# A change to a kernel

A Trainium2 kernel in Tile. Each change is traced through the code before it is run; then its result is given, and at the end why.

## The inputs

From the reference program:

~~~python
D_MODEL = 1024
BATCH = 1
SEQ = 2048
DEPTH = 2
DEC_BATCH = 1
DEC_SEQ = 512
PAST_LEN = 128
HEAD_DIM = 64
N_HEADS = D_MODEL // HEAD_DIM
N_KV_HEADS = N_HEADS // 4
GROUP = N_HEADS // N_KV_HEADS
ATTN_WIDTH = N_HEADS * HEAD_DIM
KV_WIDTH = N_KV_HEADS * HEAD_DIM
ATTN_IN_WIDTH = 2 * ATTN_WIDTH + 2 * KV_WIDTH
WINDOW = 128
BLOCK = 128
NUM_BUCKETS = 32
MAX_DISTANCE = 128
N_FGROUPS = 4
FGROUP_CH = D_MODEL // N_FGROUPS
FOURIER_WIDTH = D_MODEL
RMS_EPS = 1e-6
N_MIXERS = 2
N_ATTN_LAYERS = (DEPTH + 1) // 2
N_FOURIER_LAYERS = DEPTH // 2
kernel_name = "hybrid_window_gqa_fnet_encoder"
_drawn_inputs = setup_inputs
def setup_inputs(seed: int = 0) -> dict:
    key = jax.random.key(seed)
    ks = jax.random.split(key, 12)
    f32 = jnp.float32
    return {
        "x_prompt": jax.random.normal(ks[0], (BATCH, SEQ, D_MODEL), f32),
        "x_sample": jax.random.normal(ks[1], (DEC_BATCH, DEC_SEQ, D_MODEL), f32),
        "rel_bias": 0.5 * jax.random.normal(ks[2], (NUM_BUCKETS, N_HEADS), f32),
        "attn_norm": 1.0 + 0.02 * jax.random.normal(ks[3], (N_ATTN_LAYERS, D_MODEL), f32),
        "attn_w_in": jax.random.normal(ks[4], (N_ATTN_LAYERS, D_MODEL, ATTN_IN_WIDTH), f32) * D_MODEL ** -0.5,
        "attn_w_out": jax.random.normal(ks[5], (N_ATTN_LAYERS, ATTN_WIDTH, D_MODEL), f32) * ATTN_WIDTH ** -0.5,
        "attn_sink": 0.5 * jax.random.normal(ks[6], (N_ATTN_LAYERS, N_HEADS), f32),
        "fourier_norm": 1.0 + 0.02 * jax.random.normal(ks[7], (N_FOURIER_LAYERS, D_MODEL), f32),
        "fourier_w_gate": jax.random.normal(ks[8], (N_FOURIER_LAYERS, D_MODEL, FOURIER_WIDTH), f32) * D_MODEL ** -0.5,
        "fourier_w_out": jax.random.normal(ks[9], (N_FOURIER_LAYERS, FOURIER_WIDTH, D_MODEL), f32) * FOURIER_WIDTH ** -0.5,
        "final_norm": 1.0 + 0.02 * jax.random.normal(ks[10], (D_MODEL,), f32),
    }
def setup_inputs(seed=0):
    import zlib
    import numpy as np
    out = dict(_drawn_inputs(seed))
    spreads = {}
    factors = {'attn_norm': 8.0, 'attn_sink': 8.0, 'fourier_norm': 36.032, 'final_norm': 8.532}
    for name, (base, spread) in spreads.items():
        noise = np.random.default_rng([zlib.crc32(name.encode()), seed]).standard_normal(out[name].shape)
        drawn = base * np.exp(spread * noise) if base else spread * noise
        out[name] = __import__('jax').numpy.asarray(drawn.astype(out[name].dtype))
    for name, factor in factors.items():
        out[name] = (out[name] * factor).astype(out[name].dtype)
    return out
~~~

## The kernel

This version passes the check below. Parts that the changes do not touch are left out, as marked.

~~~python
import math
from collections import namedtuple
from contextlib import ExitStack
import concourse.bass as bass
from concourse import mybir
from concourse.masks import make_identity
from concourse._compat import with_exitstack
F32 = mybir.dt.float32
F32R = mybir.dt.float32r
BF16 = mybir.dt.bfloat16
I32 = mybir.dt.int32
AF = mybir.ActivationFunctionType
# ... lines 13 to 18 stand in the diff
SEQ = 2048
DEC = 512
T = SEQ + DEC
KD = D // P
# ... lines 23 to 27 left out
LINE = 512
LATE = (8, 9)
AGAIN = (0, 10, 11, 12)
CH = 512
CHUNKS = [(2048, SEQ, T), (0, 0, SEQ), (512, 0, SEQ), (1024, 0, SEQ), (1536, 0, SEQ)]
# ... lines 33 to 37 left out
):
    nc = tc.nc
    PE, ACT, DVE, POOL, SP = nc.tensor, nc.scalar, nc.vector, nc.gpsimd, nc.sync
    cpool = ctx.enter_context(tc.tile_pool(name="cpool", bufs=1))
    main = ctx.enter_context(tc.tile_pool(name="main", bufs=1))
    xp = ctx.enter_context(tc.tile_pool(name="xp", bufs=1))
    wstack = ctx.enter_context(ExitStack())
# ... lines 45 to 51 stand in the diff
    POOL.memset(mhalf, -0.5)
    g0s = cpool.tile([P, KD], F32, name="g0s")
    x1d = dram.tile([T, D], F32, name="x1d")
    s2d = [dram.tile([n, D], F32, name=f"s2d{i}") for i, n in enumerate((SEQ, DEC))]
# ... lines 56 to 64 left out
    def bank(name):
        if turning:
            return two_banks(name)[:, 0]
        return banks[-1].tile([P, 512], F32, tag="bank", name=name)
    turning = []
    def two_banks(name):
        return turning[0].tile([P, 2, 512], F32, tag="two", name=name)
# ... lines 72 to 87 left out
        return main.tile(shape, dtype, align_bytes=LINE, tag="hT", bufs=8, name=name)
    def inv_rms(ss, n, name, place=lambda ins: None):
        inv = main.tile([P, 8], F32, tag="inv", bufs=2, name=name)
# ... lines 91 to 93 left out
    def matmul3(out, a, b, start, stop, more=False, behind=None):
        for i, j in ((0, 0), (0, 1), (1, 0)):
            ins = pe(PE.matmul(out, a[i], b[j], start=start and i + j == 0, stop=stop and i == 1, skip_group_check=more))
            after(ins, behind)
        return ins
    def fetch_w(n, name, late=None):
        w32 = stage[late is not None or n > 19 or n in (6, 7, 18, 19)](f"w32{name}")
        load = SP.dma_start(w32, w_in[n] if n < 20 else w_out[(n - 20) // 4, (n - 20) % 4])
        if late:
            after(load, late)
        last_fetch[0] = load
        return w32
    def load_w(c, n, name, lo_engine=None, late=None, w32=None):
# ... lines 107 to 126 left out
        if late or n not in LATE + AGAIN:
# ... lines 128 to 130 left out
    def after(ins, anchor):
        if anchor is not None:
            tc.add_manual_dep(ins.ins, anchor.ins.name, ISSUE, reason="issue order")
    def seq(engine, ins):
        after(ins, chain.get(engine))
        chain[engine] = ins
        return ins
    def pe(ins):
        return seq(PE, ins) if PE in chain else ins
# ... lines 140 to 146 stand in the diff
                tok, lo_t, hi_t = CHUNKS[c]
                nt = min(640, hi_t - tok) // P
                ss = main.tile([P, 8], F32, tag="ss", bufs=2, name=f"ss{c}")
                xs = []
                def one(i):
# ... lines 152 to 157 left out
                    while len(xs) < min(nt, i + (2 if c > 1 else 1)):
                        t = len(xs)
                        xs.append(xtile([P, D], F32, f"xs{c}_{t}"))
                        after(SP.dma_start(xs[t], x[tok + t * P : tok + (t + 1) * P, :]), last_exp[0] or last_x[0])
# ... lines 162 to 181 stand in the diff
                n = min(640, hi_t - tok)
                hs, halo = [], []
                for k in range(KD):
                    if invb is None:
# ... lines 186 to 204 left out
                    if n > CH:
# ... lines 206 to 210 left out
                        )
# ... lines 212 to 221 stand in the diff
                    turned = PE.transpose(gp, g0r, ident[:KD, :KD])
                    after(turned, warm)
                elif i > WARM // 2:
                    after(warm, turned)
            spread_g = DVE.tensor_copy(g0s, gp)
            last_u, last_inv = [None, None], [None]
# ... lines 228 to 251 left out
            def bias_rows():
# ... lines 253 to 259 left out
                ohr = ap.tile([33, 512], F32R, tag="tmp", bufs=2, name="ohr")
# ... lines 261 to 267 stand in the diff
                DVE.tensor_copy(brow, bp[:NH])
                POOL.dma_start(rowd, brow)
                sk = ap.tile([P, NH], F32, tag="sk", name="sk")
# ... lines 271 to 279 stand in the diff
            kall = ap.tile([P, 4, 2, 768], F32R, align_bytes=LINE, name="kwin")
            kwin = [kall[:, g] for g in range(4)]
            vblk = {}
            last_exp, last_evac, last_mul, last_lo = [None], [None], [None], [None]
            def scaled(ps, invb, name):
                if invb is not None:
                    DVE.tensor_tensor(ps, ps, invb[:, :CH], ALU.mult)
                return ps
            def kv_proj(c, hs, halo, norms=None, early=None):
# ... lines 289 to 305 left out
                wk = early or [load_w(c, 8 + t, f"k{c}_{t}", DVE) for t in range(2)]
                def wslice(w, k, c0, n):
                    hi, lo = w[k // 4]
                    ks = slice((k % 4) * 256 + c0, (k % 4) * 256 + c0 + n)
# ... lines 310 to 321 stand in the diff
                    ACT.copy(kh, ps)
                wv = []
                if norms is not None:
                    wv.append(load_w(c, 10, f"v{c}_0", DVE))
                    steps = norms()
# ... lines 327 to 331 left out
                else:
                    for t in range(2):
                        evac_k(t, kps[t], n, own0 + P)
                wv += [load_w(c, 10 + t, f"v{c}_{t}", DVE) for t in range(len(wv), 2)]
                blocks = [(hs, own0 + i * P, (tok + own0) // P + i) for i in range(n // P)]
                if halo:
# ... lines 338 to 351 stand in the diff
                        sc = 0.5
                        if inv is not None:
                            sc = ap.tile([P, 1], F32, tag="vsc", bufs=2, name=f"vsc{c}_{b}")
                            after(DVE.tensor_scalar(sc, inv[:, i : i + 1], 0.5, None, ALU.mult), last_low[0])
                        ACT.activation(v[:, :, 0, :], vp, AF.Copy, scale=sc)
                        DVE.scalar_tensor_tensor(v[:, :, 1, :], vp, sc, f32(v[:, :, 0, :]), ALU.mult, ALU.subtract)
                        vblk[b] = v
                if norms is not None:
# ... lines 360 to 411 stand in the diff
                st = {}
                def start(behind=None):
                    bt = ap.tile([P, 2, 386], F32, tag="bias", bufs=2, name=f"b{c}_{p}")
                    load = SP.dma_start(
# ... lines 416 to 423 left out
                def sinks():
# ... lines 425 to 429 left out
                    elif not c:
                        after(ends, last_inv[0])
                def span(b):
                    gb = tok // P + b
# ... lines 434 to 459 stand in the diff
                        scale=1.0, scalar=3.0e38, op0=ALU.add, op1=ALU.min, accum_out=s[:, 386:387],
                    ))
                def exps(b, j):
                    e0, e1 = edges(b)
                    s = st[b, j]
                    last_exp[0] = seq(ACT, ACT.activation(
                        s[:, e0:e1], s[:, e0:e1], AF.Exp, bias=s[:, 386:387], scale=-1.0, accum_out=s[:, 387:388]
                    ))
                def divide(b, j, act):
# ... lines 469 to 476 left out
                    else:
                        seq(DVE, DVE.tensor_scalar(s[:, ks], s[:, ks], den, None, ALU.mult, ALU.add, accum_out=s[:, 386:387]))
                def transp(b, second):
                    gb, k0, k1 = span(b)
# ... lines 481 to 490 stand in the diff
                                rows = slice(64 * h, 64 * h + 64)
                                pe(PE.transpose(
                                    ps[h][:, kb, j, :], ss[j][rows, 1 + kb * P : 1 + (kb + 1) * P], ident[rows, rows]
# ... lines 494 to 533 stand in the diff
                        up = seq(ACT, ACT.copy(hi, o))
                        low = eng.tensor_tensor(lo, o, f32(hi), ALU.subtract)
                        if eng is DVE:
# ... lines 537 to 540 left out
                def width(b):
                    gb, k0, k1 = span(b)
                    return k1 - k0
# ... lines 544 to 563 stand in the diff
                    if place is None:
                        place = main.tile([P, 512], F32, tag="xr", bufs=3, name=f"xr{c}_{half}_{i}")
                    load = load_q.dma_start(place, x[tok + i * P : tok + (i + 1) * P, half * 512 : half * 512 + 512])
# ... lines 567 to 571 left out
                    t = ap.tile([P, 6, 512], F32, align_bytes=LINE, tag="pt", bufs=1, name=f"xrl{c}")
# ... lines 573 to 575 left out
                def evac(half):
                    if inner and half == 0:
                        places()
                    for i in range(4):
                        if inner:
# ... lines 581 to 597 stand in the diff
                    cs = slice(i * 256, i * 256 + 256)
                    after(POOL.tensor_tensor(out[:, cs], a[:, cs], b[:, cs], op), last_lo[0])
            def gate_sums(k):
                rows = []
                def load():
                    for r in (2 * k, 2 * k + 1):
                        t = xtile([P, 2, 512], F32, f"w32g{r}")
                        src = w_gate[:, r // 2, :, (r % 2) * 512 : (r % 2) * 512 + 512]
                        after(SP.dma_start(t, src.rearrange("h p c -> p h c")), last_exp[0])
                        rows.append(t)
# ... lines 608 to 625 left out
                def load():
                    for r in (k, k + 4):
                        t = xtile([P, 2, 512], F32, f"w32e{r}")
                        src = w_fout[:, r // 2, :, (r % 2) * 512 : (r % 2) * 512 + 512]
                        after(SP.dma_start(t, src.rearrange("h p c -> p h c")), last_exp[0])
                        rows.append(t)
# ... lines 632 to 639 left out
                def split(dst, row, half):
                    src = rows[row][:, half]
                    t = xtile([P, 2, 512], F32R, f"e{k}_{row}{half}")
                    seq(ACT, ACT.copy(t[:, 0], src))
                    pieces(t[:, 1], src, f32(t[:, 0]), ALU.subtract)
                    stores.append((f32(dst), f32(t)))
# ... lines 646 to 697 left out
            for c in range(len(CHUNKS)):
# ... lines 699 to 704 left out
                if c:
                    invb0 = kv_proj(c, hs, halo)
                else:
                    invb0 = kv_proj(c, hs, halo, first_norms, early)
                rowd, sk = bias
# ... lines 710 to 737 stand in the diff
                        if i == 24:
                            norm_steps = stats(c + 1)
# ... lines 740 to 746 stand in the diff
                        AHEAD[i]()
                    if c == 0 and i % 8 == 3 and 1 <= i // 8 < 3:
                        load_w(0, LATE[i // 8 - 1], f"late{i // 8}", late=last_exp[0])
                for n in range(17):
                    new = (at[n // 2], 2 * (n % 2)) if n < 16 else None
                    old = (at[(n - 1) // 2], 2 * ((n - 1) % 2)) if n else None
                    order = older = ()
                    if new:
                        order = sorted((new[1], new[1] + 1), key=new[0].width)
# ... lines 756 to 824 stand in the diff
                        op[i]()
                        op[i] = lambda: None
                tail = op
            return tail
# ... lines 829 to 835 stand in the diff
                return fp.tile(shape, dtype, align_bytes=LINE, tag="L", bufs=20, name=name)
            def right(shape, dtype, name):
                return zp.tile(shape, dtype, align_bytes=LINE, tag="R", bufs=16, name=name)
# ... lines 839 to 841 left out
            def split(t, src, lo_engine=DVE, place=lambda key, ins: ins):
                place("act", ACT.copy(t[:, 0], src))
                for cs in (slice(0, 256), slice(256, 512)) if lo_engine is POOL else (slice(0, 512),):
                    place("dve", lo_engine.tensor_tensor(t[:, 1, cs], src[:, cs], f32(t[:, 0, cs]), ALU.subtract))
                return t[:, 0], t[:, 1]
# ... lines 847 to 883 left out
                def __init__(self, n, ts):
                    self.n, self.ts, self.x, self.ps, self.A, self.F, self.S = n, ts, [None, None], {}, {}, {}, {}
                    self.zs = [None, None]
                def load(self, i, queue=SP):
                    t = self.ts[i]
                    self.x[i] = xtile([P, D], F32, f"x1_{t}")
                    queue.dma_start(self.x[i], x1d[t * P : (t + 1) * P, :])
# ... lines 891 to 926 left out
                def parts(self, i):
                    self.S[i] = split(left([P, 2, 512], F32R, f"S{i}_{self.n}"), self.F[i])
# ... lines 929 to 989 left out
            def gates(pr, hooks):
# ... lines 991 to 993 left out
                X = psum2.tile([P, 512], F32, tag="acc", name=f"X{n}")
# ... lines 995 to 998 left out
                    th = main.tile([P, 512], F32, tag="xr", bufs=3, name=f"gt{pr.ts[i]}_{half}")
# ... lines 1000 to 1084 left out
            for i, s in enumerate(tail):
# ... lines 1086 to 1090 left out
                if i in (8, 10):
                    pairs[1].norms((8, 10).index(i) ^ 1)
                if 1 <= i < 9:
                    w, k = split_steps[i - 1]
# ... lines 1095 to 1100 stand in the diff
            def turns1(pr):
# ... lines 1102 to 1161 left out
            gfb = fp.tile([P, D], F32, tag="gb", bufs=1, name="gfb")
# ... lines 1163 to 1242 left out
                def scaled():
                    ins = placed("dve", DVE.scalar_tensor_tensor(x2, x2, inv[:, 0:1], gfb, ALU.mult, ALU.mult))
                    after(ins, last_b[0])
                    after(SP.dma_start(out_rows(r), x2), last_read[0])
# ... lines 1247 to 1274 left out
            class Outs:
                def __init__(self, k1, us):
                    self.n, self.us, self.ps, self.A, self.F, self.S, self.x2 = k1, us, {}, {}, {}, {}, None
                def load(self):
                    self.x2 = [residual(r) for u, r in self.us]
# ... lines 1280 to 1320 left out
                def rest(self):
                    self.halve(3)
                    self.own(1, 1)
                def products(self, hooks, last=False):
# ... lines 1325 to 1347 left out
                    X = psum2.tile([P, 512], F32, tag="acc", name=f"Xo{self.n}")
# ... lines 1349 to 1362 left out
                    else:
                        ya, yb = zt("ya"), zt("yb")
                        weighed = DVE.tensor_tensor(ya, xa, gfb, ALU.mult)
# ... lines 1366 to 1398 left out
                    inv = main.tile([P, 8], F32, tag="inv", bufs=2, name="invl")
# ... lines 1400 to 1443 left out
                def get():
                    s2s.extend(gated(name, r, place) for r, place in zip(tiles, s2_places))
# ... lines 1446 to 1508 left out
            A, S = ALU.add, ALU.subtract
# ... lines 1510 to 1521 left out
            turning.append(es.enter_context(tc.tile_pool(name="psum4", bufs=2, space=PSUM, reuse_waits="tile")))
# ... lines 1523 to 1560 left out
                t = main.tile([P, 512], F32, tag="xr", bufs=3, name=name)
# ... lines 1562 to 1635 left out
    half, exact = 16, 8
# ... lines 1637 to 1646 left out
    def parts(a):
        m, e = np.frexp(a)
        hi = np.ldexp(np.round(m * 4096.0) / 4096.0, e)
        return hi.astype(np.float32), (a - hi).astype(np.float32)
# ... lines 1651 to 1657 left out
    for k1 in range(9):
        th = 2.0 * np.pi * ((n2 * (k1 + 16 * k2)) % SEQ) / SEQ
        cs, sn = parts(np.cos(th)), parts(np.sin(th))
# ... lines 1661 to 1706 left out
~~~

## The check

Each version is built for the chip and then run in the instruction-level simulator with its race detector on. The run must end, and the outputs must be finite and agree with the reference within bounds. A version can fail by a data race, a semaphore race, a deadlock, NaN or inf, wrong values, a read of memory that it has not written, or a refusal by the build. The simulator fills memory that was never written with NaN and refuses most reads of bytes that still belong to an earlier tile. Tile gives a tile its slot at its first write; tiles of one tag take their slots in the order in which the code first writes them, while other ready work may be reordered; a deadlock over slots is found when the kernel is built.

## Change 1, to the kernel above

~~~diff
--- before.py
+++ after.py
@@ -13,6 +13,7 @@
 ALU = mybir.AluOpType
 PSUM = bass.MemoryType.PSUM
 ISSUE = mybir.DependencyInfo(mybir.DependencyClass.NoSync, mybir.DependencyReason.DATA)
+DONE = mybir.DependencyInfo(mybir.DependencyClass.Sync, mybir.DependencyReason.DATA)
 DRAM = bass.MemoryType.DRAM
 P = 128
 D = 1024
@@ -45,7 +46,9 @@
     wp = wstack.enter_context(tc.tile_pool(name="wp", bufs=1, side="right"))
     dram = ctx.enter_context(tc.tile_pool(name="dram", bufs=1, space=DRAM))
     pstack = ctx.enter_context(ExitStack())
-    banks = [pstack.enter_context(tc.tile_pool(name="psum", bufs=4, space=PSUM))]
+    banks = []
+    pj = pstack.enter_context(tc.tile_pool(name="psum", bufs=1, space=PSUM)).tile([P, 4, 512], F32, name="pj")
+    spt = pstack.enter_context(tc.tile_pool(name="spsum", bufs=1, space=PSUM)).tile([P, 4, 512], F32, name="spt")
     ident = cpool.tile([P, P], F32, name="ident")
     make_identity(nc, ident)
     mhalf = cpool.tile([P, 8], F32, name="mhalf")
@@ -140,7 +143,6 @@
     def attention_phase():
         with ExitStack() as es:
             ap = es.enter_context(tc.tile_pool(name="attn", bufs=1))
-            spsum = es.enter_context(tc.tile_pool(name="spsum", bufs=1, space=PSUM))
             stage.append(lambda name: wp.tile([P, D], F32, align_bytes=LINE, tag="uT", bufs=8, name=name))
             stage.append(lambda name: xtile([P, D], F32, name))
             def stats(c):
@@ -162,20 +164,29 @@
                 return [lambda i=i: one(i) for i in range(nt + 1)] + [
                     lambda: inv_rms(ss, nt, f"inv{c}", lambda ins: seq(DVE, ins) if c > 1 else None)
                 ]
-            def spread(c, inv, place=None):
+            def spread_halves(c, inv):
                 tok, lo_t, hi_t = CHUNKS[c]
                 nt = min(640, hi_t - tok) // P
-                if c:
-                    invb = ap.tile([P, 640], F32, tag="invb", name=f"invb{c}")
-                else:
-                    invb = main.tile([P, 512], F32, tag="xr", bufs=3, name=f"invb{c}")
-                step = 3 if place is None else 4
-                for i0 in range(0, nt, step):
-                    m = min(step, nt - i0)
-                    ps = spt[3 - i0 // 3][:, 2:386] if place is None else place
-                    for i in range(m):
-                        PE.transpose(ps[:, i * P : (i + 1) * P], inv[:, i0 + i : i0 + i + 1].to_broadcast([P, P]), ident)
-                    last_inv[0] = ACT.copy(invb[:, i0 * P : (i0 + m) * P], ps[:, : m * P])
+                invb = ap.tile([P, 640], F32, tag="invb", name=f"invb{c}")
+                for i in range(nt):
+                    for h in range(2):
+                        rows = slice(64 * h, 64 * h + 64)
+                        pe(PE.transpose(
+                            spt[:, 2 + h, i * 64 : i * 64 + 64], inv[rows, i : i + 1].to_broadcast([64, P]), ident[rows, rows]
+                        ))
+                by_half = invb.rearrange("p (i h q) -> p h i q", h=2, q=64)
+                for h in range(2):
+                    last_inv[0] = ACT.copy(
+                        by_half[:, h, :nt], spt[:, 2 + h, : nt * 64].rearrange("p (i q) -> p i q", q=64)
+                    )
+                return invb
+            def spread(c, inv, place):
+                tok, lo_t, hi_t = CHUNKS[c]
+                nt = min(640, hi_t - tok) // P
+                invb = main.tile([P, 512], F32, tag="xr", bufs=3, name=f"invb{c}")
+                for i in range(nt):
+                    PE.transpose(place[:, i * P : (i + 1) * P], inv[:, i : i + 1].to_broadcast([P, P]), ident)
+                last_inv[0] = ACT.copy(invb[:, : nt * P], place[:, : nt * P])
                 return invb
             def make_h(c, invb, between={}):
                 tok, lo_t, hi_t = CHUNKS[c]
@@ -212,10 +223,10 @@
                         halo.append((hl[:, k % 4, 0], hl[:, k % 4, 1]))
                 return hs, halo
             idle = nc.const_aps.tensor(1.0, [P, 512], BF16)
-            ps = bank("idle")
+            ps = pj[:, 3]
             g0r = ap.tile([KD, P], F32, tag="tmp", bufs=2, name="g0r")
             ACT.dma_start(g0r, g0.rearrange("(k p) -> k p", p=P))
-            gp = bank("g0t")[:, :KD]
+            gp = pj[:, 2, :KD]
             for i in range(WARM):
                 warm = PE.matmul(ps, idle[:, :P], idle, start=True, stop=True)
                 if i == WARM // 2:
@@ -261,7 +272,7 @@
                 POOL.tensor_copy(ohr, oh)
                 after(ACT.copy(rbs[:, 0], rb), last_h[0])
                 after(DVE.tensor_tensor(rbs[:, 1], rb, f32(rbs[:, 0]), ALU.subtract), last_h[1])
-                bp = bank("bp")
+                bp = pj[:, 0]
                 for part in range(2):
                     PE.matmul(bp[:NH], rbs[:, part], ohr, start=not part, stop=part == 1)
                 brow = ap.tile([NH, 512], F32, tag="tmp", bufs=2, name="brow")
@@ -271,9 +282,6 @@
                 after(SP.dma_start(sk, bass.AP(sink.tensor, sink.offset, [[0, P], [1, NH]])), last_x[0])
                 DVE.tensor_scalar(sk, sk, -1.0, None, ALU.mult)
                 return rowd, sk
-            spt = []
-            for i in range(4):
-                spt.append(spsum.tile([P, 512], F32, name=f"spt{i}"))
             def zeros(s):
                 for cs in (slice(0, 2), slice(386, 388)):
                     DVE.memset(s[:, cs], 0.0)
@@ -310,12 +318,12 @@
                     return hi[:, ks], lo[:, ks]
                 def cols(h, c0, n):
                     return h[0][:, c0 : c0 + n], h[1][:, c0 : c0 + n]
-                kps = [spt[1 + t][:, :n] for t in range(2)]
+                kps = [(pj if c else spt)[:, 1 + t, :n] for t in range(2)]
                 for k in range(KD):
                     for t in range(2):
                         matmul3(kps[t], wslice(wk, k, t * P, P), cols(hs[k], own0, n), k == 0, k == KD - 1)
                 if halo:
-                    ps = spt[3][:, :256]
+                    ps = pj[:, 3, :256]
                     for k in range(KD):
                         matmul3(ps, halo[k], wslice(wk, k, 0, 256), k == 0, k == KD - 1)
                     kh = ap.tile([P, 256], F32, tag="tmp", bufs=2, name=f"kh{c}")
@@ -338,14 +346,15 @@
                     blocks.append((halo, 0, tok // P + 4))
                 for i0 in range(0, len(blocks), 4):
                     group = blocks[i0 : i0 + 4]
-                    ps = [bank(f"vp{c}_{i0}_{i}")[:, :256] for i in range(1 if norms else 0, len(group))]
                     if norms:
-                        ps.insert(0, spt[3][:, :256])
+                        ps = [spt[:, 3, :256]] + [pj[:, i, :256] for i in range(1, 4)]
+                    else:
+                        ps = [spt[:, i, :256] for i in range(4)] if not i0 else [pj[:, 2, :256]]
                     for k in range(KD):
                         for i, (src, c0, b) in enumerate(group):
                             matmul3(ps[i], cols(src[k], c0, P), wslice(wv, k, 0, 256), k == 0, k == KD - 1)
                         if norms is not None and k == 4:
-                            invb = spread(c, inv, spt[0])
+                            invb = spread(c, inv, spt[:, 0])
                     for i, (src, c0, b) in enumerate(group):
                         v = ap.tile([P, 4, 2, HD], F32R, align_bytes=LINE, tag="v", bufs=6, name=f"v{c}_{b}")
                         vp = ps[i].rearrange("p (g d) -> p g d", g=4)
@@ -360,52 +369,67 @@
                     for t in range(2):
                         evac_k(t, kps[t], n, own0 + P)
                 if halo:
-                    pt = spt[0][:, :256]
+                    pt = pj[:, 3, :256]
                     for t in range(2):
                         PE.transpose(pt[:, t * P : t * P + P], kh[:, t * P : t * P + P], ident)
                         evac_k(t, pt[:, t * P : t * P + P], P, CH + P)
-                for t in range(4):
-                    zeros(spt[t])
+                for t in range(2):
+                    zeros(spt[:, t])
                 return invb
-            def qg_proj(c, p, hs, res, invb=None):
-                steps = []
+            class Product:
+                def __init__(self, place, left, right):
+                    self.ps, self.left, self.right, self.done, self.last = place, left, right, 0, [None, None]
+                def parts(self, k, rows):
+                    a, b = self.left(k), self.right(k)
+                    return [t[rows] for t in a], [t[rows] for t in b]
+                def flags(self):
+                    self.done += 1
+                    return {"start": self.done == 1, "stop": self.done == 6 * KD, "skip_group_check": True}
+                def whole(self, k):
+                    first = self.done == 0
+                    self.done += 6
+                    matmul3(self.ps, self.left(k), self.right(k), first, self.done == 6 * KD, True)
+            def beside(*pairs):
+                for upper, lower in pairs:
+                    both = []
+                    for h, unit in enumerate((upper, lower)):
+                        if unit is not None:
+                            both.append((unit[0], h) + unit[0].parts(unit[1], slice(64 * h, 64 * h + 64)))
+                    for i, j in ((0, 0), (0, 1), (1, 0)):
+                        for out, h, a, b in both:
+                            ordered(out.last, h, pe(PE.matmul(out.ps, a[i], b[j], **out.flags())))
+            def ordered(last, h, ins):
+                if last[1 - h] is not None:
+                    tc.add_manual_dep(ins.ins, last[1 - h].ins.name, DONE, reason="other rows of a bank")
+                    last[1 - h] = None
+                last[h] = ins
+            def qg_proj(c, i, hs, res, invb=None):
+                p, which = i // 2, "qg"[i % 2]
+                n = 12 + p if i % 2 else p
                 st = {}
                 def fetch():
-                    for which, n in (("q", p), ("g", 12 + p)):
-                        st["w32" + which] = fetch_w(n, f"{which}{c}_{p}")
+                    st["w32"] = fetch_w(n, f"{which}{c}_{p}")
                 def load():
-                    for which, n in (("q", p), ("g", 12 + p)):
-                        st[which] = load_w(c, n, f"{which}{c}_{p}", None if p else DVE, w32=st.get("w32" + which))
-                def mm(which, k):
-                    if k == 0:
-                        st["ps" + which] = bank(f"{which}p{c}_{p}")
+                    st["w"] = load_w(c, n, f"{which}{c}_{p}", None if p else DVE, w32=st.get("w32"))
+                def left(k):
                     ks = slice(k * P, (k + 1) * P)
-                    w = st[which]
-                    matmul3(st["ps" + which], (w[0][:, ks], w[1][:, ks]), hs[k], k == 0, k == KD - 1)
+                    return [t[:, ks] for t in st["w"]]
+                out = Product(pj[:, i % 4], left, lambda k: hs[k])
                 def evac_q():
-                    ps = scaled(st["psq"], invb, f"q{p}")
+                    ps = scaled(out.ps, invb, f"q{p}")
                     qab = ap.tile([P, 2, CH], F32R, align_bytes=LINE, tag="qab", bufs=2, name=f"qab{c}_{p}")
                     seq(ACT, ACT.activation(qab[:, 0], ps, AF.Copy, scale=-0.125))
                     lo = DVE.scalar_tensor_tensor(qab[:, 1], ps, -0.125, f32(qab[:, 0]), ALU.mult, ALU.subtract)
                     seq(DVE, lo)
                     res["q"] = qab
                 def evac_g():
-                    ps = scaled(st["psg"], invb, f"g{p}")
+                    ps = scaled(out.ps, invb, f"g{p}")
                     th = ap.tile([P, CH], F32, tag="tmp", bufs=2, name=f"th{c}_{p}")
                     seq(ACT, ACT.activation(th, ps, AF.Tanh, scale=0.5))
                     s = ap.tile([P, CH], F32, tag="s", bufs=2, name=f"s{c}_{p}")
                     seq(DVE, DVE.scalar_tensor_tensor(s, th, 1.0, ps, ALU.add, ALU.mult))
                     res["s"] = s
-                def one(which, evac, k):
-                    mm(which, k)
-                    if k == KD - 1:
-                        if c == p == 0 and which == "g":
-                            late.append(evac)
-                        else:
-                            evac()
-                for which, evac in (("q", evac_q), ("g", evac_g)):
-                    steps += [lambda which=which, evac=evac, k=k: one(which, evac, k) for k in range(KD)]
-                return fetch, load, steps
+                return fetch, load, out, evac_g if i % 2 else evac_q
             def attention(c, p, res, uTs):
                 tok, lo_t, hi_t = CHUNKS[c]
                 g = p // 2
@@ -434,26 +458,24 @@
                     k0 = 1 if tok + b * P == lo_t else 0
                     k1 = 2 if tok + (b + 1) * P == hi_t else 3
                     return gb, k0, k1
-                def scores(b, banks):
+                def scores(b):
                     gb, k0, k1 = span(b)
                     for i, (qp, kp) in enumerate(((0, 0), (0, 1), (1, 0))):
                         for j in range(2):
                             rows = slice(64 * j, 64 * j + 64)
                             pe(PE.matmul(
-                                banks[j][:, 2 + k0 * P : 2 + k1 * P],
+                                spt[:, j, 2 + k0 * P : 2 + k1 * P],
                                 res["q"][rows, qp, b * P : (b + 1) * P],
                                 kwin[g][rows, kp, b * P + k0 * P : b * P + k1 * P],
                                 start=i == 0,
                                 stop=i == 2,
                             ))
-                    for j in range(2):
-                        st["ps", b, j] = banks[j]
                 def edges(b):
                     gb, k0, k1 = span(b)
                     return (1 + k0 * P, 386) if k1 == 3 else (0, 1 + k1 * P)
                 def biased(b, j):
                     e0, e1 = edges(b)
-                    ps = st.pop(("ps", b, j))
+                    ps = spt[:, j]
                     s = st[b, j] = ap.tile([P, 388], F32, tag="S", bufs=5, name=f"S{c}_{p}_{b}_{j}")
                     seq(DVE, DVE.tensor_tensor_reduce(
                         out=s[:, e0:e1], in0=ps[:, 1 + e0 : 1 + e1], in1=st["bias"][:, j, 386 - e1 : 386 - e0][:, ::-1],
@@ -481,10 +503,7 @@
                     ss = [st.pop((b, j)) for j in range(2)]
                     if not second:
                         st["pts"] = ap.tile([P, 2, 2, 3, 2, P], F32R, align_bytes=LINE, tag="pt", bufs=1, name=f"pts{c}_{p}_{b}")
-                    ps = [bank(f"pt{c}_{p}_{b}_{h}")[:, :384] for h in range(2 - second)]
-                    if second:
-                        ps.append(spt[0][:, 2:386])
-                    ps = st["pt", b] = [t.rearrange("p (k j q) -> p k j q", k=3, j=2) for t in ps]
+                    ps = [spt[:, 2 + h, :384].rearrange("p (k j q) -> p k j q", k=3, j=2) for h in range(2)]
                     for j in range(2):
                         for kb in range(k0, k1):
                             for h in range(2):
@@ -494,40 +513,54 @@
                                 ))
                 def parts(b):
                     gb, k0, k1 = span(b)
-                    for h, ps in enumerate(st.pop(("pt", b))):
+                    for h in range(2):
+                        ps = spt[:, 2 + h, :384].rearrange("p (k j q) -> p k j q", k=3, j=2)
                         hi, lo = (st["pts"][:, i, b % 2, k0:k1, :, 64 * h : 64 * h + 64] for i in range(2))
                         seq(ACT, ACT.copy(hi, ps[:, k0:k1]))
                         seq(DVE, DVE.tensor_tensor(lo, ps[:, k0:k1], f32(hi), ALU.subtract))
-                def av(b):
-                    gb, k0, k1 = span(b)[0], span(b)[1], span(b + 1)[2]
+                def av(b, places):
                     pts = st.pop("pts")
-                    out = st["av"] = bank(f"av{c}_{p}_{b}")
-                    by_b = out.rearrange("p (b c) -> p b c", b=2)
-                    todo = [(gb, slice(1, 4, 2), by_b), (gb + 1, slice(2, 5, 2), by_b)]
-                    if k0 == 0:
-                        todo.append((gb - 1, 0, out[:, :256]))
-                    if k1 == 3:
-                        todo.append((gb + 2, 5, out[:, 256:]))
-                    for n, (kb, at, to) in enumerate(todo):
-                        v = vblk[kb][:, g].rearrange("p a d -> p (a d)")
-                        for part in range(2):
-                            pt = pts[:, part].rearrange("p b k h q -> p (b k) (h q)")[:, at]
-                            pe(PE.matmul(
-                                to, v, pt, start=n == part == 0, stop=part == 1 and n in (1, len(todo) - 1),
-                                skip_group_check=n > 1,
-                            ))
+                    st["av"] = places
+                    products, last = [], [[None, None], [None, None]]
+                    for i in range(2):
+                        gb, k0, k1 = span(b + i)
+                        for kb in range(k0, k1):
+                            v = vblk[gb - 1 + kb][:, g].rearrange("p a d -> p (a d)")
+                            for part in range(2):
+                                pt = pts[:, part, i, kb].rearrange("p h q -> p (h q)")
+                                products.append((i, v, pt))
+                    by_block = [[m for m in products if m[0] == i] for i in range(2)]
+                    def half(swap):
+                        todo = by_block[::-1] if swap else by_block
+                        for n in range(max(map(len, todo))):
+                            for h in range(2):
+                                if n < len(todo[h]):
+                                    i, v, pt = todo[h][n]
+                                    rows = slice(64 * h, 64 * h + 64)
+                                    ordered(last[i], h, pe(PE.matmul(
+                                        places[i][:, :256], v[rows], pt[rows], start=not swap and n == 0,
+                                        stop=swap and n == len(todo[h]) - 1, skip_group_check=True,
+                                    )))
+                    return lambda: half(False), lambda: half(True)
                 def out_evac(b):
-                    ps = st.pop("av").rearrange("p (b h q) -> p b h q", b=2, h=2)
+                    places = st.pop("av")
                     t2 = ap.tile([64, 2, 2, P], F32, tag="t2", bufs=1, name=f"t2{c}_{p}_{b}")
-                    last_evac[0] = seq(ACT, ACT.copy(t2, ps[64:128]))
+                    if isinstance(places, list):
+                        groups = [(slice(i, i + 1), t[:, None, :256]) for i, t in enumerate(places)]
+                    else:
+                        groups = [(slice(0, 2), places.whole[:, :, :256])]
+                    groups = [(at, t.rearrange("p b (h q) -> p b h q", h=2)) for at, t in groups]
+                    for at, ps in groups:
+                        last_evac[0] = seq(ACT, ACT.copy(t2[:, at], ps[64:128]))
                     cs = slice(b * P, (b + 2) * P)
                     uT = st["uT"]
                     if p == 7 and b == 2:
-                        o, eng = ps[:, :, 0], DVE
+                        o, eng = groups[0][1][:, :, 0], DVE
                     else:
                         o, eng = ap.tile([P, 2, P], F32, tag="o", bufs=2, name=f"o{c}_{p}_{b}"), POOL
-                    for j in range(2):
-                        seq(DVE, DVE.tensor_tensor(o[64 * j : 64 * j + 64], ps[0:64, :, j], t2[:, :, j], ALU.add))
+                    for at, ps in groups:
+                        for j in range(2):
+                            seq(DVE, DVE.tensor_tensor(o[64 * j : 64 * j + 64, at], ps[0:64, :, j], t2[:, at, j], ALU.add))
                     s, hi, lo = (t.rearrange("p (b q) -> p b q", b=2) for t in (res["s"][:, cs], uT[:, 0, cs], uT[:, 1, cs]))
                     eng.tensor_tensor(o, o, s, ALU.mult)
                     def split():
@@ -544,20 +577,21 @@
                 return start, sinks, width, scores, biased, exps, divide, transp, parts, av, out_evac
             def out_proj(c, uTs):
                 tok = CHUNKS[c][0]
-                steps = []
                 st = {}
-                def mm(half, k, tiles):
-                    if k == 0 and 3 in tiles:
-                        own = [bank(f"op{c}_{half}_{i}") for i in range(3 if half else 1)]
-                        st["ps"] = own + spt[:1] if half else spt[1:] + own
-                    if k % 2 == 0 and 3 in tiles:
-                        st["w", k // 2] = load_w(c, 20 + half * 4 + k // 2, f"o{c}_{half}_{k}")
-                    hi, lo = st["w", k // 2]
-                    ws = slice((k % 2) * 512, (k % 2) * 512 + 512)
+                def load(half, m):
+                    st[half, m] = load_w(c, 20 + half * 4 + m, f"o{c}_{half}_{2 * m}")
+                def product(half, i):
+                    def left(k):
+                        return [t[:, i * P : (i + 1) * P] for t in uTs[k]]
+                    def right(k):
+                        return [t[:, (k % 2) * 512 : (k % 2) * 512 + 512] for t in st[half, k // 2]]
+                    return Product(spt[:, i] if half else pj[:, (3, 2, 1, 0)[i]], left, right)
+                outs = [[product(half, i) for i in range(4)] for half in range(2)]
+                def mm(half, k, tiles=range(4)):
+                    if half and k % 2 == 0:
+                        load(half, k // 2)
                     for i in tiles:
-                        cs = slice(i * P, (i + 1) * P)
-                        a = (uTs[k][0][:, cs], uTs[k][1][:, cs])
-                        matmul3(st["ps"][i], a, (hi[:, ws], lo[:, ws]), k == 0, k == KD - 1)
+                        outs[half][i].whole(k)
                 inner = c < len(CHUNKS) - 1
                 load_q, store_q = SP if inner else POOL, POOL
                 def residual(half, i, place=None):
@@ -581,17 +615,25 @@
                             xt = ahead[half, i]
                         else:
                             xt = residual(half, i, res_tile.pop(0) if res_tile and i == 3 else None)
-                        DVE.tensor_tensor(xt, xt, st["ps"][i], ALU.add)
+                        DVE.tensor_tensor(xt, xt, outs[half][i].ps, ALU.add)
                         store = store_q.dma_start(x1d[tok + i * P : tok + (i + 1) * P, half * 512 : half * 512 + 512], xt)
                         if inner and half:
                             after(store, last_mul[0])
-                steps += [lambda k=k: mm(0, k, (3,)) for k in range(6)]
-                steps += [lambda k=k: mm(0, k, range(3)) for k in range(6)]
-                steps += [lambda k=k: mm(0, k, range(4)) for k in range(6, KD)]
-                steps.append(lambda: evac(0))
-                steps += [lambda k=k: mm(1, k, range(4)) for k in range(KD)]
+                def rest():
+                    for k in (3, 4, 5, 6):
+                        outs[0][0].whole(k)
+                    for i in (1, 2):
+                        outs[0][i].whole(6)
+                    mm(0, 7)
+                steps = [rest, lambda: evac(0)]
+                steps += [lambda k=k: mm(1, k) for k in range(KD)]
                 steps.append(lambda: evac(1))
-                return steps
+                return load, outs[0], steps
+            class Both:
+                def __init__(self, whole):
+                    self.whole = whole
+                def __getitem__(self, i):
+                    return self.whole[:, i]
             Heads = namedtuple("Heads", "start sinks width scores biased exps divide transp parts av out_evac")
             def pieces(out, a, b, op):
                 for i in range(2):
@@ -710,28 +752,38 @@
                 uTs = []
                 res = [{} for p in range(8)]
                 at = [Heads(*attention(c, p, res[p], uTs)) for p in range(8)]
-                fetches, loads, work = [], [], []
-                for p in range(8):
-                    fetch, load, steps = qg_proj(c, p, hs, res[p], invb0)
-                    fetches.append(fetch)
-                    loads.append(load)
-                    work += steps
+                fetches, loads, o, evacs = zip(*(qg_proj(c, i, hs, res[i // 2], invb0) for i in range(16)))
+                load_op, op_tiles, op = out_proj(c, uTs)
+                loads += tuple(lambda m=m: load_op(0, m) for m in range(4))
                 loads[0]()
+                loads[1]()
                 at[0].start()
                 at[0].sinks()
-                ahead_n = 16 if c == 0 else 12
                 chain.pop(PE, None)
-                for s in work[:8]:
-                    s()
-                loads[1]()
-                for s in work[8:ahead_n]:
-                    s()
-                m = 15 * KD - ahead_n
-                quota = [m * (i + 1) // 27 - m * i // 27 for i in range(27)] + [4, 4]
-                assert sum(quota) == len(work) - ahead_n
-                work = work[ahead_n:]
-                op = out_proj(c, uTs)
-                split = None
+                for k in range(KD):
+                    o[0].whole(k)
+                evacs[0]()
+                loads[2]()
+                loads[3]()
+                loads[4]()
+                for k in range(4):
+                    o[1].whole(k)
+                four = range(4)
+                def fills(n):
+                    t0, t1, t2, t3 = op_tiles
+                    if n < 14:
+                        x, y, z = (o + (t3,))[n + 1 : n + 4]
+                        return [((y, k), (x, 4 + k)) for k in four], [((y, 4 + k), (z, k)) for k in four]
+                    if n == 14:
+                        return [((t3, k), (o[15], 4 + k)) for k in four], [
+                            ((t3, 4), (t2, 0)), ((t3, 5), (t2, 1)), ((t2, 0), (t3, 4)), ((t2, 1), (t3, 5)),
+                        ]
+                    if n == 15:
+                        return [((t2, 2 + k), (t1, k)) for k in four], [((t1, k), (t2, 2 + k)) for k in four]
+                    return [((t1, 4), (t0, 0)), ((t1, 5), (t0, 1))], [
+                        ((t0, 0), (t1, 4)), ((t0, 1), (t1, 5)), ((t0, 2), (t3, 6)), ((t3, 6), (t0, 2)),
+                    ]
+                out_evac = None
                 def extra(i):
                     nonlocal norm_steps, invb, inv
                     if c + 1 < len(CHUNKS):
@@ -740,7 +792,7 @@
                         if i >= (38 if c else 24) and i % (2 if c else 4) == 0 and norm_steps:
                             inv = norm_steps.pop(0)()
                         elif i == 56:
-                            invb = spread(c + 1, inv)
+                            invb = spread_halves(c + 1, inv)
                     if c in EXTRA and i in EXTRA[c]:
                         EXTRA[c][i]()
                     if c == len(CHUNKS) - 1 and i in AHEAD:
@@ -756,69 +808,73 @@
                     if old:
                         older = sorted((old[1], old[1] + 1), key=lambda b: 0 if c else old[0].width(b))
                     behind = None
-                    if c == 0 and n in (8, 10):
-                        fetches[n // 2 + 2]()
+                    if c == 0 and n in (6, 8):
+                        for i in (n + 6, n + 7):
+                            fetches[i]()
                         behind = last_fetch[0]
                     if n % 2 == 0 and n < 14:
                         at[n // 2 + 1].start(behind)
-                    if n % 2 and n // 2 + 2 < 8:
-                        loads[n // 2 + 2]()
                     chain.setdefault(PE, None)
+                    first, second = fills(n)
+                    if n == 0:
+                        beside(*(((o[1], 4 + k), (o[2], k)) for k in four))
+                    if old:
+                        old[0].transp(older[0], 0)
                     if new:
                         one, two = order
                         on_act = new[1] if c else one
-                        new[0].scores(one, spt[:2])
-                        if c:
-                            new[0].scores(two, spt[2:])
+                        new[0].scores(one)
+                    split = out_evac() if out_evac else None
+                    if old:
+                        old[0].parts(older[0])
+                    if new:
                         for j in range(2):
                             new[0].biased(one, j)
-                    if old:
-                        old[0].transp(older[0], 0)
-                    if new and not c:
-                        new[0].scores(two, spt[2:])
+                        for j in range(2):
+                            new[0].exps(one, j)
+                    if split:
+                        split()
+                    beside(*first)
+                    if new:
+                        new[0].divide(one, 0, False)
+                        new[0].divide(one, 1, on_act == one)
+                    if n < 15:
+                        evacs[n + 1]()
+                        loads[n + 5]()
                     if old:
                         old[0].transp(older[1], 1)
-                    ahead_j = 2 if n == 15 else 1 if c and old else 0
                     if new:
-                        for j in range(ahead_j):
-                            new[0].biased(two, j)
+                        new[0].scores(two)
                     if old:
-                        for b in older:
-                            old[0].parts(b)
+                        old[0].parts(older[1])
                     if new:
                         for j in range(2):
-                            new[0].exps(one, j)
-                    if split and c:
-                        split()
-                        split = None
-                    if new:
-                        for j in range(ahead_j, 2):
                             new[0].biased(two, j)
-                        while late:
-                            late.pop()()
-                        new[0].divide(one, 0, False)
                         for j in range(2):
                             new[0].exps(two, j)
-                        new[0].divide(one, 1, on_act == one)
                         for j in range(2):
                             new[0].divide(two, j, j and on_act == two)
-                    for i in range(quota[2 * n] if n < 15 else 18 - n):
-                        (work or op).pop(0)()
-                    if split:
-                        split()
-                        split = None
+                    cut = 2 if n == 14 else 3
+                    beside(*second[:cut])
                     if old:
-                        old[0].av(old[1])
-                        split = old[0].out_evac(old[1])
+                        if n > 14:
+                            places = Both(spt[:, 0:2])
+                        elif n % 4 == 3:
+                            places = [pj[:, 3], pj[:, 0]]
+                        else:
+                            places = Both(pj[:, n % 4 : n % 4 + 2])
+                        halves = old[0].av(old[1], places)
+                        halves[0]()
+                    beside(*second[cut : cut + 1])
+                    if old:
+                        halves[1]()
+                        out_evac = lambda old=old: old[0].out_evac(old[1])
+                    beside(*second[cut + 1 :])
                     if n % 2 and n < 15:
                         at[n // 2 + 1].sinks()
                     for i in range(4 * n, 4 * n + 4):
                         extra(i)
-                    if n == 16:
-                        split()
-                    half = quota[2 * n + 1] if n < 14 else 4 if n == 14 else 2
-                    for i in range(half):
-                        (work or op).pop(0)()
+                out_evac()()
                 chain.pop(PE)
                 if c == len(CHUNKS) - 1:
                     for i in range(2):
@@ -829,7 +885,6 @@
     def fourier_phase(tail):
         with ExitStack() as es:
             fp = es.enter_context(tc.tile_pool(name="four", bufs=1, reuse_waits="tile"))
-            psum2 = es.enter_context(tc.tile_pool(name="psum2", bufs=3, space=PSUM, side="right", reuse_waits="tile"))
             gb = fp.tile([P, D], F32, tag="gb", bufs=1, name="g1b")
             mir = fp.tile([P, 8], I32, name="mir")
             def left(shape, dtype, name):
@@ -1095,6 +1150,7 @@
                     take(ready[w, k], k, left, *{"T": ("T2", "T1"), "B": ("B11", "B22")}[w])
             wstack.close()
             pstack.close()
+            psum2 = es.enter_context(tc.tile_pool(name="psum2", bufs=3, space=PSUM, side="right", reuse_waits="tile"))
             p3 = es.enter_context(ExitStack())
             banks.append(p3.enter_context(tc.tile_pool(name="psum3", bufs=5, space=PSUM, reuse_waits="tile")))
             zp = es.enter_context(tc.tile_pool(name="zp", bufs=1, side="right", reuse_waits="tile"))
~~~

### Trace

1. The hunks, in order.
- `DONE`: a Sync manual dependency.
- PSUM: the rotating 4-slot pool becomes a single tile, `pj`, and the four `spt` tiles of `spsum` become one, `spt`, each [P,4,512] fp32 (4 banks). `banks` starts empty, and `spsum` moves to `pstack`.
- `spread_halves`: 64-row transposes into `spt` banks 2 and 3. `spread` keeps only the `place` form.
- Warm-up, `gp` and `bp` take fixed `pj` banks 3, 2 and 0.
- `kv_proj`: fixed banks for K, halo and V. `zeros` runs on `spt` banks 0 and 1 only.
- `Product`, `beside`, `ordered`: projections are split into 64-row halves, with DONE edges between halves.
- `scores` uses `spt` 0/1, `transp` and `parts` use `spt` 2/3, and `av` is split by row halves into `places`.
- `out_proj` uses `pj` (3,2,1,0) for half 0 and `spt` for half 1.
- New schedule: `fills`, `loads[n + 5]`, and a deferred `out_evac`.
- `psum2` opens after `pstack.close()`.

2. Does PSUM fit? `pj` and `spt` take 8 of the 8 banks until `pstack.close()`. Afterwards `psum2` (3) and `psum3` (5) take 8. `bank()` reads `banks[-1]`, which fails while the list is empty. Every printed attention use is replaced. `gates` names `psum2`, now bound later. Its call site and most of lines 847 to 1094 are left out.

3. Is every product completed exactly once? `stop` falls at `done == 48`. A half unit adds 3 and `whole` adds 6.
- `o[1]`: whole k0-3 gives 24. The n=0 `beside` adds upper k4-7, and `first` at n=0 (x=o[1]) adds lower k4-7, so 48 is reached before `evacs[1]`.
- `o[2]`: lower k0-3 at n=0, upper k0-3 (`first`, y), upper k4-7 (`second`), lower k4-7 at n=1, then `evacs[2]`.
- `o[15]`: z at 12, y at 13, x at 14.
- `t3`: lower 0-3 (n=13), upper 0-3, both halves of 4 and 5 (n=14), both halves of 6 (n=16), 7 in `rest`.
- `t2`: 0 and 1 (n=14), 2-5 (n=15), then 6 and 7.
- `t1`: 0-3 (n=15), 4 and 5 (n=16), then 6 and 7.
- `t0`: 0-2 (n=16), 3-6 and 7 in `rest`.
Each sums to 48, and `start` falls on the first matmul written.

4. Do `pj` banks collide? In the second half of trip n, y=o[n+2] and z=o[n+3] hold banks (n+2)%4 and (n+3)%4.
- `av` takes n%4 and n%4+1. These are free because o[n] and o[n+1] are already evacuated.
- n=1: banks 1,2. n=3: `[pj[:, 3], pj[:, 0]]`. n=14: banks 2,3, while t3 is on 0 and t2 on 1.
- The deferred `out_evac()` at trip n+1 precedes `beside(*second)`, whose z reuses bank n%4, so that bank is read before it is rewritten.
- At n=15, t1 starts on bank 2 in `first`, after `out_evac`. t0 starts on bank 3 at n=16.
- `av` at n=15 and 16 uses `spt` 0/1. Its start clears bits, not data. It writes columns 0-255 after `biased(two)`, and no `scores` follows in that chunk. The next `kv_proj` writes V there, evacuates it, and `zeros` restores columns 0,1,386,387 that `biased` reads.
- `p == 7 and b == 2` sees a `Both`, so `groups[0][1][:, :, 0]` is [P,2,P] as needed.

5. Are the weights loaded before use? `loads[n+5]` follows `evacs[n+1]`. o[n+3] first needs load n+3, written at trip n-2, or in the prologue for 0-4.
- `load_op(0, m)` lands at n=11..14. t3's k0-3 at n=13 needs m=0,1, k4/5 at n=14 needs m=2, and k6 at n=16 needs m=3.
- `uTs[k]` is finished by `split` at trip 2k+3. k=3 at n=13, k=5 at n=14 and k=6 at n=16 are all ready.
- o[n+2] to o[n+5] are live when load n+5 is written, which matches the former two pairs. The slot count in `load_w` is left out.

6. Are two row tiles in one bank ordered? The Trainium skill, "PSUM — Partial Sum Buffer", states that different row tiles may not write one bank at the same time and that software must synchronise them. Tile gives two TensorE writes queue order only.
- In `beside`, paired products sit in different banks, and a change of half on one product takes `DONE` from `last[1 - h]`.
- In `av`, `half(True)` waits through `last[i]` on `half(False)`.
- `scores`, `transp` and `spread_halves` keep rows 0-63 and 64-127 on separate banks consistently.

7. Are handovers between owners ordered? Each `Product` and each `av` starts with an empty `last`.
- `av` block 0 (upper rows) lands on the bank that o[n] last wrote with lower rows. `evacs[n]` read it in between, so the ACT/DVE read waits for that write and the new write waits for the read.
- z after `av` is separated the same way by `out_evac`.
- `spread_halves` follows `parts` reads of banks 2/3, and its `ACT.copy` precedes the next `transp`. For nt=5 it uses 320 columns, inside one bank. `by_half` places token i·128+64h+q correctly.

8. What of full-array writes next to half-array writes? `whole` neither consults nor sets `last`.
- `o[1].whole(0..3)` writes `pj` bank 1 with 128 rows. The n=0 `beside` then writes bank 1 with rows 0-63, with no read and no DONE edge between them.
- In `rest`, `outs[0][0].whole(3)` writes bank 3 after `(t0, 2)` lower. `whole(6)` and `mm(0, 7)` follow half writes on banks 2, 1 and 0, the last being `(t3, 6)` upper.
- The Trainium skill, "TensorE: Matmul & The Clock Gate", ties concurrency to distinct row groups and states that matmuls start and end in program order. A 128-row matmul shares its rows with either half, so these pairs contend for the same sub-arrays and are not two disjoint row tiles.
- The measured collision concerns row tiles of one tiling mode. For mixed modes the Trainium skill does not say, so these pairs rest on the shared rows alone and remain a possible bank conflict.

9. Slots moved by the deferral. `res["s"]` (tag `s`, 2 slots) of head p is last read by `out_evac` at the top of trip 2p+3. The s of p+2 is written by `evacs[2p+5]` at trip 2p+4, after that read. `qab` of p+2 comes at trip 2p+3, after head p's scores end at 2p+1. `pts` is consumed by `av` before the next `parts`. No cycle forms there.

10. Weighing. Counts, banks, zeros and DONE edges close on printed lines. No fault is certain. The riskiest new access is the half-row write into a shared bank, closed by `tc.add_manual_dep(ins.ins, last[1 - h].ins.name, DONE, ...)`. Next comes the unguarded full-to-half handover of step 8 (a possible data race), then the unseen weight slots and uses of `psum2`. The forecast is that the version passes.

Verdict before the run: it passes the check (chance of passing: 62 in 100).

### Result

The version failed with a data race.

~~~text
PsumBankConflict: PSUM bank conflict (core 0): PE WRITE(pj_72) and the earlier PE WRITE(pj_72) both use PSUM bank 2, partitions 0-31, and nothing orders them: the earlier instruction is PE instruction #231 and engine PE is only synchronized with PE instructions through #195. PSUM collision: two Tensor Engine matmuls from different row tiles (stationary operands at SBUF partitions 64 and 0, tiling mode 64x128) write the same PSUM bank quadrant (partitions 0-127 and 0-127) without ordering. The PE array runs different row tiles of one tiling mode concurrently; on trn2 this is NRT error 1004 (PSUM_COLLISION) at 4 or more fp32 columns per matmul and silently wrong sums at 1-2 columns.
Prior Instruction I-578 :  PE Matmult out=[dt.float32@pj_72_set+1024:[[2048, 128], [1, 512]]] in=[dt.float32r@h0_3_204_set+65536:[[1024, 64], [1, 512]], dt.float32r@wq0_1_513_set+132480:[[2048, 64], [1, 128]]] start_tensor_calc=False stop_tensor_calc=False tile_size=(64, 128) tile_position=(64, 0) 
Current Instruction I-591 :  PE Matmult out=[dt.float32@pj_72_set+1024:[[2048, 128], [1, 512]]] in=[dt.float32r@h0_0_185_set:[[1024, 64], [1, 512]], dt.float32r@wq0_1_513_set:[[2048, 64], [1, 128]]] start_tensor_calc=False stop_tensor_calc=False tile_size=(64, 128) tile_position=(0, 0) 
~~~

## Trying a fix

Step 6 took the DONE edge of `ordered` for a wait, and the run refutes that. The prior write, I-578, is the lower (1, 0) matmul of `(o[2], 3)` in the opening `beside` of n=0: 132480 is row 64 (64*2048), low part 1024, column 384. The current write, I-591, is the upper (0, 0) matmul of `(y, 0)` with y=o[2] in `first`. Both use `pj` bank 2. They are exactly the pair that `tc.add_manual_dep(..., DONE, ...)` joins, yet PE is synchronized only through #195, so this edge between two matmuls yields queue order and no wait. A repair needs a completion that passes through another engine. A DVE read of the bank, traced before the matmul of the other half, waits for the old write and is waited for by the new one. Every change of half goes through `ordered`, in `beside` and in `av`, so both callers are mended.

~~~diff
--- before.py
+++ after.py
@@ -14,5 +14,4 @@
 PSUM = bass.MemoryType.PSUM
 ISSUE = mybir.DependencyInfo(mybir.DependencyClass.NoSync, mybir.DependencyReason.DATA)
-DONE = mybir.DependencyInfo(mybir.DependencyClass.Sync, mybir.DependencyReason.DATA)
 DRAM = bass.MemoryType.DRAM
 P = 128
@@ -398,10 +397,12 @@
                     for i, j in ((0, 0), (0, 1), (1, 0)):
                         for out, h, a, b in both:
-                            ordered(out.last, h, pe(PE.matmul(out.ps, a[i], b[j], **out.flags())))
-            def ordered(last, h, ins):
-                if last[1 - h] is not None:
-                    tc.add_manual_dep(ins.ins, last[1 - h].ins.name, DONE, reason="other rows of a bank")
+                            handover(out.last, h, out.ps)
+                            pe(PE.matmul(out.ps, a[i], b[j], **out.flags()))
+            def handover(last, h, place):
+                if last[1 - h]:
+                    seen = ap.tile([P, 1], F32, tag="vsc", bufs=2, name="seen")
+                    seq(DVE, DVE.tensor_copy(seen, place[:, :1]))
                     last[1 - h] = None
-                last[h] = ins
+                last[h] = True
             def qg_proj(c, i, hs, res, invb=None):
                 p, which = i // 2, "qg"[i % 2]
@@ -538,8 +539,9 @@
                                     i, v, pt = todo[h][n]
                                     rows = slice(64 * h, 64 * h + 64)
-                                    ordered(last[i], h, pe(PE.matmul(
+                                    handover(last[i], h, places[i])
+                                    pe(PE.matmul(
                                         places[i][:, :256], v[rows], pt[rows], start=not swap and n == 0,
                                         stop=swap and n == len(todo[h]) - 1, skip_group_check=True,
-                                    )))
+                                    ))
                     return lambda: half(False), lambda: half(True)
                 def out_evac(b):
~~~

Column 0 lies in every output of both callers, so each read follows the old half and precedes the new one by real data dependencies. The scratch shares the tag `vsc` and needs no new space, and its writes follow the DVE chain in program order, so no cycle is expected. The reads fall inside open accumulation groups, which the chip allows but the simulator might refuse. Left-out lines and faults hidden behind this first race remain the larger risk. Chance of passing: 66 in 100.

The patched version passed the check.

The run confirms that a data-dependent DVE read at each change of half satisfies the check (the patched version was not run on a chip). It cures the fault: the matmul of the other half now waits for the read. `seq(DVE, ...)` also places each read behind the DVE work before it in the chain, which the rule does not ask for. "A repair needs a completion that passes through another engine" is too wide: the run showed one matmul-to-matmul edge without a wait. Between `whole` and half writes no read was added.

## Why change 1 failed

The rule is in the message and in the Trainium skill, "PSUM — Partial Sum Buffer": different row tiles must not write one bank at once, and software must synchronise them. Before the change each projection used 128 rows per matmul, and the 64-row `scores` kept each half in its own bank. An overlap of these 512-column writes would be a collision on a chip; six `scores` matmuls lie between, and whether they suffice stays open.

The trace in hindsight. Step 6 visited the place and closed it wrongly: "a change of half on one product takes `DONE` from `last[1 - h]`". Step 10 repeated it, naming the riskiest access correctly and calling it "closed by `tc.add_manual_dep(...)`".

Step 6 had also written "Tile gives two TensorE writes queue order only". The calls of `ordered` show that both ends of the edge are `PE.matmul` instructions, with no read of the bank between them, and `DONE` is new in this change. The question should have stayed open and ranked first, at `o[2]`, n=0.

The same step's "`half(True)` waits through `last[i]`" rests on that assumption too and is likely false (not run alone).

The counts and banks of steps 3 to 5 and 9 hold, but for one detail of step 4: of the four columns that `zeros` writes, `biased` reads only 1 and 386; nothing follows from this. The full-to-half handover of step 8 stands unchanged in the patched version. The checker accepts it, which settles nothing about the chip.

To carry over. When a change lets two row tiles write one PSUM bank in turn, check what instruction actually waits for the earlier write to complete. A manual Sync edge from one matmul to another gave no wait here, while a DVE read of the bank, traced between the two halves, satisfied the check.
